# A change to a kernel

A Trainium2 kernel in raw Bass. Each change is traced through the code before it is run; then its result is given, and at the end why.

## The inputs

From the reference program:

~~~python
D_MODEL = 1024
BATCH = 1
SEQ = 512
DEPTH = 2
CHUNK = 64
MIX_WIDTH = D_MODEL
ATT_HEADS = 8
ATT_HEAD_DIM = 64
ATT_WIDTH = ATT_HEADS * ATT_HEAD_DIM
LEFT_CHUNKS = 8
BAND = (LEFT_CHUNKS + 1) * CHUNK
REL_CLIP = 256
RET_HEADS = 4
RET_HEAD_DIM = 128
RET_WIDTH = RET_HEADS * RET_HEAD_DIM
SPLIT_WIDTHS = (ATT_WIDTH, ATT_WIDTH, ATT_WIDTH, ATT_WIDTH,
                RET_WIDTH, RET_WIDTH, RET_WIDTH, RET_WIDTH)
IN_WIDTH = sum(SPLIT_WIDTHS)
EPS = 1e-6
ROPE_BASE = 10000.0
NEG_INF = -1e30
DEPTH_2 = 1
D_MIX = D_MODEL
N_MIXERS = 4
GROUP_W = D_MIX // N_MIXERS
HEAD_DIM = 64
N_HEADS_GROUP = GROUP_W // HEAD_DIM
QK_SCALE = HEAD_DIM ** -0.5
POOL_WINDOWS = (2, 4, 8, 16)
POOL_CH = GROUP_W // len(POOL_WINDOWS)
MAX_WINDOW = 16
RWKV_DECAY_LORA = 64
RWKV_A_LORA = 64
RWKV_GATE_LORA = 128
RWKV_COLS = 3 * GROUP_W + RWKV_DECAY_LORA + RWKV_A_LORA + RWKV_GATE_LORA
RWKV_GN_EPS = 64e-5
GLA_GATE_LORA = 16
GLA_GATE_TAU = 16.0
GLA_COLS = 4 * GROUP_W + GLA_GATE_LORA
def setup_inputs(seed=0):
    out = dict(first_inputs(seed))
    for name, value in second_inputs(seed + 1).items():
        if name != "x":
            out[name + "_2"] = value
    return out
def setup_inputs(seed=0):
    import zlib
    import numpy as np
    out = dict(_drawn_inputs(seed))
    spreads = {}
    factors = {'rel_bias': 6.771,
     'pool_b_2': 8.0,
     'rwkv_w2_2': 2.879,
     'rwkv_k_k_2': 15.825,
     'rwkv_ln_w_2': 2.683,
     'rwkv_ln_b_2': 29.314}
    for name, (base, spread) in spreads.items():
        noise = np.random.default_rng([zlib.crc32(name.encode()), seed]).standard_normal(out[name].shape)
        drawn = base * np.exp(spread * noise) if base else spread * noise
        out[name] = __import__('jax').numpy.asarray(drawn.astype(out[name].dtype))
    for name, factor in factors.items():
        out[name] = (out[name] * factor).astype(out[name].dtype)
    return out
~~~

## The kernel

This version passes the check below. Parts that the changes do not touch are left out, as marked.

~~~python
import itertools
import math
from contextlib import ExitStack
import concourse.bass as bass
import numpy as np
from concourse import mybir
F32 = mybir.dt.float32
F32R = mybir.dt.float32r
I32 = mybir.dt.int32
ALU = mybir.AluOpType
ACT = mybir.ActivationFunctionType
AX_X = mybir.AxisListType.X
P = 128
SEQ = 512
D = 1024
KT = D // P
TT = SEQ // P
CHUNK = 64
CLIP = 256
ATT_HEADS, ATT_DIM = 8, 64
# ... lines 21 to 25 left out
FT = D_FF // P
G = 256
UNIT = 1024
RAW = 4
SPLIT = 3
BANKS = 8
LEVELS = (64, 32, 16, 8, 4, 2, 1)
ORDER = (32, 16, 8, 4, 2, 1, 64, 128, 256)
# ... lines 34 to 37 left out
FFN_NORM, MIX_NORM, LAST_NORM = (2, 4), 3, 6
MID_NORM = FFN_NORM[0]
GAINS = ("gain0", "gain1", "final norm_ffn1", "norm_mix", "norm_ffn2", "final_gain", "norm_final")
NEXT_NORM = {0: 1, 1: MID_NORM, 2: MIX_NORM, 3: 4, 4: LAST_NORM}
# ... lines 42 to 48 stand in the diff
FILL_STEPS = (2, 1, 1, 1) * 4
OUT_STEPS = ((0, 1, 0), (0, 1, 1), (1, 1, 0), (0, 0, 0), (0, 0, 1), (1, 1, 1), (1, 0, 0), (1, 0, 1))
# ... lines 51 to 75 left out
        self.sems, self.count, self.at, self.bank = {}, {}, {}, {}
# ... lines 77 to 80 left out
            self.sems[name] = self.ctx.enter_context(self.nc.semaphore(name.replace(" ", "_")))
# ... lines 82 to 85 left out
    def of(self, name, *key):
        if self.known is None:
            return self.sem(name), 1
        name, value = self.known[(name, *key)]
        return self.sem(name), value
class Engine:
    def __init__(self, e, signals):
        self.e, self.signals, self.last, self.seen = e, signals, None, {}
    def up(self, name, *key, by=1):
        s, sem = self.signals, SHARED_BY.get(name, name)
        s.count[sem] = s.count.get(sem, 0) + by
        s.at[(name, *key)] = self.last = (sem, s.count[sem])
        return s.sem(sem), by
    def mark(self, name, *key):
        if self.last:
            self.signals.at[(name, *key)] = self.last
    def before(self):
        return self.signals.sem(self.last[0]), self.last[1]
    def wait_ge(self, sem, value):
        if value > self.seen.get(sem.name, 0):
            self.seen[sem.name] = value
            self.e.wait_ge(sem, value)
def unit_order(t):
    order = []
# ... lines 110 to 123 left out
    order += mixer_tiles(0, 1)
    order += mixer_tiles(10, 12, 11, 13) + mixer_group(0)
    order += mixer_tiles(14, 16, 15, 17) + [t["w_mix_ga"]]
# ... lines 127 to 133 stand in the diff
        self.nc, self.names, self.at, self.end = nc, names, -(-at // 32) * 32, end
    def room(self, name, *shape, dt=F32):
        self.names[name] = self.names.get(name, 0) + 1
        size = -(-int(np.prod(shape)) * 4 // 32) * 32
        assert self.at + size <= self.end, (name, self.at + size, self.end)
        h = self.nc.alloc_sbuf_tensor_at(f"sb_{name}_{self.names[name]}", [P, *shape], dt, offset=self.at)
        self.at += size
        return h[(slice(None),) * (1 + len(shape))]
class Memory:
    def __init__(self, nc, ctx):
        names = {}
        region = lambda at, end: Region(nc, names, at, end)
        stay = region(nc.sbuf_base, nc.sbuf_usable_end // 32 * 32)
        end = stay.end
# ... lines 148 to 169 left out
        self.banks = [ctx.enter_context(nc.psum_tensor(f"bank{i}", [P, 512], F32)) for i in range(BANKS)]
# ... lines 171 to 205 left out
        m.gate, m.up = r.room("gate", 2, SEQ), r.room("up", 2, SEQ)
        return m
    def mixers(self, region, rotary_at, xg_at, phase_at, end):
        m = self.mix = Stage()
        r = region(phase_at, end)
        m.mixer = r.room("mixer", N_MIXER)
        m.rows = r.room("rows", 2, G)
# ... lines 213 to 221 stand in the diff
            kq, c2 = r.room(f"kq_{name}", 2, 2, SEQ), r.room(f"c_{name}", 2, SEQ)
            k2, q2 = kq[:, 0], kq[:, 1]
# ... lines 224 to 243 left out
        m.tokA, m.tokB = r.room("tokA", TT, 512), r.room("tokB", TT, 512)
# ... lines 245 to 255 left out
        r = region(factors_at, kept_at)
        m.X, m.XT, m.AT = (r.room(n, 4, TT * P) for n in ("X", "XT", "AT"))
        at_AT = r.at - 4 * 4 * TT * P
# ... lines 259 to 265 stand in the diff
        m.U = flat(m.kkE).rearrange("p (a b) -> p a b", b=G)
    def columns(self, name):
        at, n = COLS[name]
        return self.cols[:, at:at + n]
    def col(self, name, i, rows=slice(0, P)):
        if name == GAINS[MID_NORM]:
            return self.mid_gain[:, i:i + 1]
        at = COLS[name][0] + i
        return self.cols[rows, at:at + 1]
    def table(self, name):
        at, n = MIXER[name]
# ... lines 277 to 287 left out
def tiles(ap):
    return ap.rearrange("p (a b) -> p a b", b=P)
# ... lines 290 to 295 left out
    at = slice(m, 2 * m) if right else slice(0, m)
# ... lines 297 to 306 left out
def blk(i):
    return slice(i * P, (i + 1) * P)
# ... lines 309 to 315 left out
def tensor_engine(e, s, mem, units):
    p, of, bank = Engine(e, s), s.of, s.bank
    banks, x = mem.banks, mem.x
    emptied, held, turn, used = [None] * BANKS, set(), [0], [0]
    def take(key, freed_by):
        i = turn[0] % BANKS
        while i in held:
            turn[0] += 1
            i = turn[0] % BANKS
        turn[0] += 1
        if emptied[i]:
            p.wait_ge(*of(*emptied[i]))
        bank[key], emptied[i] = i, freed_by
        return i
    def group(out, pairs, *signal):
        for n, (lhsT, rhs) in enumerate(pairs):
            made = e.matmul(out, lhsT, rhs, start=n == 0, stop=n == len(pairs) - 1)
        if signal:
            made.then_inc(*p.up(*signal))
    def transposes(i, blocks, *signal):
        for n, in_ in enumerate(blocks):
            made = e.transpose(banks[i][:, blk(n)], in_, mem.ident)
        made.then_inc(*p.up(*signal))
    def next_unit():
        n = used[0]
        used[0] += 1
        p.wait_ge(*of("weights split", n))
        width, slot = units[n].shape[-1], n % SPLIT
        return n, mem.w_high[:, slot, 0:width], mem.w_low[:, slot, 0:width]
    def three_passes(out, w, v, first, last):
        e.matmul(out, w[0], v[0], start=first, stop=False)
        e.matmul(out, w[0], v[1], start=False, stop=False)
        return e.matmul(out, w[1], v[0], start=False, stop=last)
    def feature_major(key, freed_by, n_units, k_tiles, rhs, made):
        i, k = take(key, freed_by), 0
        held.add(i)
        for _ in range(n_units):
            n, high, low = next_unit()
            for j in range(high.shape[-1] // P):
                if made(k):
                    p.wait_ge(*of(*made(k)))
                last = three_passes(banks[i][:, :], (high[:, blk(j)], low[:, blk(j)]), rhs(k), k == 0,
                                    k == k_tiles - 1)
                k += 1
            last.then_inc(*p.up("weights used", n))
        p.mark(*key)
        held.discard(i)
    def feature_steps(key, freed_by, k_tiles, rhs, made):
        i = take(key, freed_by)
        held.add(i)
        n, high, low = next_unit()
        for k in range(k_tiles):
            p.wait_ge(*of(*made(k)))
            last = three_passes(banks[i][:, :], (high[:, blk(k)], low[:, blk(k)]), rhs(k), k == 0, k == k_tiles - 1)
# ... lines 370 to 376 left out
    def token_major(name, key, pieces, norm):
# ... lines 378 to 380 left out
        for u in range(KT // 2):
            n, high, low = next_unit()
            step = 0
            for j in range(2):
                k, c = 2 * u + j, slice(j * 512, (j + 1) * 512)
                for t, i in enumerate(out):
                    a = (mem.xg_high[:, k, blk(t)], mem.xg_low[:, k, blk(t)])
                    last = three_passes(banks[i][:, :], a, (high[:, c], low[:, c]), k == 0, k == KT - 1)
# ... lines 389 to 448 left out
        for _ in token_major("rv", n, 1, n):
# ... lines 450 to 475 left out
        for _ in beside:
# ... lines 477 to 542 left out
        for _ in filling:
# ... lines 544 to 570 left out
        order = [(what, f) for f in range(FT) for what in ("gate", "up")]
# ... lines 572 to 583 left out
    def mixers():
# ... lines 585 to 597 left out
        def linear_attention(name, fill):
# ... lines 599 to 606 left out
            def scores(n):
                size, x2 = ORDER[n], m.E2[n % 2]
                p.wait_ge(*of("factors", name, n))
                if size <= 64:
                    two = [take(("pairs", name, n, k), ("pairs taken", name, n, k)) for k in range(2)]
                    for g in range(2):
                        for t in range(TT):
                            for k, i in enumerate(two):
                                et, at = x2[64 * k:64 * k + 64, g, blk(t)], g * G + t * 64
                                made = e.matmul(banks[i][:, at:at + 64].rearrange("p (n c) -> p n c", c=size), et,
                                                halves(et, size, True), start=True, stop=True)
                                if g and t == TT - 1:
                                    made.then_inc(*p.up("pairs", name, n, k))
# ... lines 620 to 637 left out
            last = len(ORDER) - 1
            for half in range(2):
                i = take(("mixed", name, half), ("mixed landed", name, half))
                p.wait_ge(*of("near done", name))
                p.wait_ge(*of("far", name, last, 3))
# ... lines 643 to 659 left out
        def gla_steps():
# ... lines 661 to 666 left out
            for f in range(2):
                i = take(("gla gate", f), ("gla sized", f))
                p.wait_ge(*of("gla a landed"))
# ... lines 670 to 682 left out
        def rwkv_steps():
            for f in range(8):
                projected("rwkv", f, "rwkv landed", f)
                yield
        def operand_steps():
            yield
            for f in range(2):
                for what, r in (("sigma", slice(0, 64)), ("a gate", slice(64, 128))):
                    i = take((what, f), (what, f))
                    p.wait_ge(*of("rwkv tanh"))
# ... lines 693 to 700 left out
            for half in range(2):
                i = take(("gate out", half), ("g tok", half))
                p.wait_ge(*of("rwkv sigmoid"))
# ... lines 704 to 715 left out
            for t in range(TT):
                for f in range(2):
                    at = 4 * t + 2 * f
# ... lines 719 to 725 stand in the diff
                next(projections)
            elif n < 3:
                next(values_g)
                next(projections)
            elif n < 6:
                next(projections)
                if n > 3:
                    next(projections, None)
# ... lines 734 to 741 stand in the diff
        inverse(m)
        p.mark("TensorE at", "recurrence")
        recurrence(m)
    def inverse(m):
# ... lines 746 to 768 left out
        def side_products():
            for h in HEADS:
# ... lines 771 to 774 left out
                p.wait_ge(*of("tokB", TT - 1))
# ... lines 776 to 782 left out
        for size in (2, 4, 8, 16, 32):
            half_of = lambda ap, right, size=size: lambda t: halves(ap[:, blk(t)], size, right)
            compact = lambda b, t, size=size: b[:, t * 64:(t + 1) * 64].rearrange("p (n c) -> p n c", c=size)
            def product(h):
                p.wait_ge(*of("below", size, h))
                p.wait_ge(*of("X made", size, h))
                per_tile(("Pm product", size, h), ("Pm", size, h), tile_of(m.CT[:, h % 2, :]), tile_of(m.X[:, h, :]),
                         whole)
            def updates(h):
                p.wait_ge(*of("Pm", size, h))
                p.wait_ge(*of("XT made", size, h))
# ... lines 794 to 808 left out
        for _ in side:
            pass
        for h in HEADS:
            p.wait_ge(*of("Gv", h))
            p.wait_ge(*of("XT made", 64, h))
            per_tile(("W1 product", h), ("W1", h), tile_of(m.XT[:, h, :]),
                     lambda t: m.Gv[:, h, t * 64:(t + 1) * 64], cols64)
            r = slice(64 * (h % 2), 64 * (h % 2) + 64)
# ... lines 817 to 843 stand in the diff
        for c in range(n_chunks):
            t, r = c // 2, slice(64 * (c % 2), 64 * (c % 2) + 64)
            i = take(("carried", c), ("U", c))
# ... lines 847 to 851 left out
            if c % 2 == 0:
                o = take(("rwkv out", t), ("rwkv out landed", t))
                held.add(o)
            for f in range(2):
# ... lines 856 to 862 stand in the diff
                for f in range(2):
                    lo, hi = blk(f), slice(G + f * P, G + (f + 1) * P)
                    group(banks[i][:, lo], [(m.tokA[r, t, hi], m.tokB[r, t, hi]),
                                            (m.tokB[r, t, lo], m.U[r, t, lo])], "S step", c)
            if c % 2 == 1:
                p.wait_ge(*of("U", c))
                p.wait_ge(*of("M_rb", 3))
                for h in HEADS:
# ... lines 871 to 873 left out
                    made = e.matmul(banks[o][:, o_cols], m.M_rb[:, h, blk(t)], m.U[:, t, o_cols], start=False,
                                    stop=True, skip_group_check=True)
                made.then_inc(*p.up("rwkv out", t))
# ... lines 877 to 901 stand in the diff
        transposes(i, [m.y_tok["rwkv"][:, t, blk(f)] for f in range(2)], "turned y", "rwkv", t)
    p.wait_ge(*of("ones"))
# ... lines 904 to 910 left out
def vector_engine(e, s, mem, units):
    v, of, x = Engine(e, s), s.of, mem.x
    done, used = [0], [0]
    def bank(*key):
        return mem.banks[s.bank[key]]
    def tt(out, a, b, op, *signal):
        v.wait_ge(*v.before())
        e.tensor_tensor(out, a, b, op).then_inc(*v.up(*signal))
# ... lines 919 to 921 left out
    def stt(out, a, scalar, b, op0, op1, *signal):
        v.wait_ge(*v.before())
        e.scalar_tensor_tensor(out=out, in0=a, scalar=scalar, in1=b, op0=op0, op1=op1).then_inc(*v.up(*signal))
# ... lines 925 to 927 left out
    def reduce(out, in_, *signal):
        v.wait_ge(*v.before())
        e.tensor_reduce(out, in_, AX_X, ALU.add).then_inc(*v.up(*signal))
    def scan(out, data, *signal):
        v.wait_ge(*v.before())
        e.tensor_tensor_scan(out, mem.table("restart"), data, 0.0, ALU.mult, ALU.add).then_inc(*v.up(*signal))
# ... lines 934 to 938 left out
    def fence(*key):
        v.mark("VectorE at", *key)
        for name in ("TensorE at", "ScalarE at", "GpSimdE at"):
            if s.known and (name, *key) in s.known:
                v.wait_ge(*of(name, *key))
    def split_through(end):
        while done[0] < min(end, len(units)):
# ... lines 946 to 948 left out
            v.wait_ge(*of("weights high", n))
            tt(mem.w_low[:, slot, 0:width], mem.raw[:, n % RAW, 0:width],
               mem.w_high[:, slot, 0:width].bitcast(F32), ALU.subtract, "weights split", n)
    def use(n=1):
        for _ in range(n):
            split_through(used[0] + SPLIT)
            used[0] += 1
    def xg_low(norm, f):
        v.wait_ge(*of("xg high", norm, f))
# ... lines 958 to 1000 left out
    def layers_normed(f):
        v.wait_ge(*of("mid ready"))
        stt(x[:, f, :], x[:, f, :], mem.col("final_gain", f), mem.inv_mid, ALU.mult, ALU.mult, *STEP)
# ... lines 1004 to 1009 stand in the diff
        if NEXT_NORM[n] != LAST_NORM:
# ... lines 1011 to 1028 left out
        for part in (part1, part2, part3):
            stt(m.angle, m.turns, -part, m.angle, ALU.mult, ALU.add, *STEP)
        ts(m.angle, m.angle, math.pi * (1 - 1e-7), -math.pi * (1 - 1e-7), ALU.min, ALU.max, "angle")
    def layer(n):
# ... lines 1033 to 1069 left out
        for _ in product("rv", 1):
# ... lines 1071 to 1087 left out
        for _ in beside:
# ... lines 1089 to 1097 left out
        def turn_output(t):
            part = (slice(None), slice(None), blk(t))
            v.wait_ge(*of("ret high", n, t))
            tt(m.ret_low[part], tiles(bank("turned y", n, t)[:, :]), m.ret_high[part].bitcast(F32), ALU.subtract,
               "ret low", n, t)
        def filler():
# ... lines 1104 to 1150 left out
        for _ in filling:
# ... lines 1152 to 1166 left out
        last = len(OUT_STEPS) - 1
# ... lines 1168 to 1194 left out
    def mixers():
# ... lines 1196 to 1281 left out
        q2, k2, c2, _ = m.operands["hgrn"]
        low = m.E2[0]
        for f in range(2):
            use()
            v.wait_ge(*of("hgrn q", f))
            tt(q2[:, f, :], bank("hgrn q", f)[:, :], mem.inv_rms, ALU.mult, "hgrn q landed", f)
            use()
            v.wait_ge(*of("hgrn k", f))
            tt(k2[:, f, :], bank("hgrn k", f)[:, :], mem.inv_rms, ALU.mult, "hgrn k landed", f)
            v.wait_ge(*of("hgrn silu", f))
            v.wait_ge(*of("hgrn sigmoid", f))
# ... lines 1293 to 1297 left out
        v.wait_ge(*of("hgrn logs"))
        tt(c2, c2, low, ALU.add, *STEP)
        def gla_steps():
            q2, k2, c2, v2 = m.operands["gla"]
            for f in range(2):
                use()
                v.wait_ge(*of("gla q", f))
# ... lines 1305 to 1307 left out
                v.wait_ge(*of("gla k", f))
# ... lines 1309 to 1311 left out
            v.wait_ge(*of("gla a", 0))
            tt(m.ga[0:16, :], bank("gla a", 0)[0:16, :], mem.inv_rms[0:16, :], ALU.mult, "gla a landed")
            for f in range(2):
                v.wait_ge(*of("gla gate", f))
                ts(c2[:, f, :], bank("gla gate", f)[:, :], mem.col("gla_b", f), 0.0, ALU.add, ALU.min, "gla low", f)
            yield
            v.wait_ge(*of("gla logs"))
            tt(flat(c2), flat(c2), flat(v2[:, 0:2, :]), ALU.subtract, *STEP)
            yield
        values_h, others, values_g = value_steps("hgrn"), gla_steps(), value_steps("gla")
# ... lines 1322 to 1332 left out
        def rwkv_steps():
            for f in range(8):
                shifted = m.shifted[:, f % 2, :]
                use()
                v.wait_ge(*of("rwkv", f))
                if f >= 2:
                    v.wait_ge(*of("rwkv own", f - 2))
                tt(shifted, bank("rwkv", f)[:, :], mem.inv_rms, ALU.mult, "rwkv landed", f)
                v.wait_ge(*of("rwkv own", f))
                stt(m.mixed[:, f, 1:], shifted[:, 0:SEQ - 1], mem.col("rwkv_mu", f), m.mixed[:, f, 1:],
                    ALU.mult, ALU.add, "rwkv mixed", f)
                yield
        rr, rk, kk, eI = m.mixed[:, 0:2, :], m.mixed[:, 2:4, :], m.bI, m.rE
        def operand_steps():
            yield
            norms = small[:, 176:192]
            v.wait_ge(*of("key norm"))
            ts(norms, bank("key norm")[:, 0:16], 1e-24, None, ALU.max, ALU.bypass, "key floored")
            yield
            v.wait_ge(*of("sigma", 1))
            for f in range(2):
                scan(m.cum[:, f, :], m.sigma[:, f, :], "sigma summed", f)
            tt(m.tmp, m.cum, m.sigma, ALU.subtract, "sigma before")
            for f in range(2):
                v.wait_ge(*of("key turned", f))
                stt(kk[:, f, :], rk[:, f, :], mem.col("rwkv_k_k", f), bank("key turned", f)[:, :], ALU.mult, ALU.mult,
                    "key scaled", f)
            yield
            v.wait_ge(*of("a gate", 1))
            v.wait_ge(*of("rwkv exps"))
            tt(m.kkE, kk, m.tmp, ALU.mult, *STEP)
            tt(m.bI, kk, m.a_gate, ALU.mult, *STEP)
            stt(m.bI, m.bI, -1.0, eI, ALU.mult, ALU.mult, *STEP)
            yield
            for f in range(2):
                ts(m.tmp[:, f, :], m.a_gate[:, f, :], 1.0, mem.col("rwkv_k_a", f), ALU.subtract, ALU.mult, *STEP)
                stt(rk[:, f, :], m.tmp[:, f, :], 1.0, rk[:, f, :], ALU.add, ALU.mult, *STEP)
                stt(m.sigma[:, f, :], rr[:, f, :], mem.col("rwkv_r_k", f), rk[:, f, :], ALU.mult, ALU.mult, *STEP)
            yield
# ... lines 1372 to 1378 stand in the diff
                finish_hgrn()
                next(projections)
            elif n < 3:
                next(values_g)
                next(projections)
            elif n < 6:
                next(projections)
                if n > 3:
# ... lines 1387 to 1393 stand in the diff
        recurrence(m)
    def inverse(m, finish_gla):
        fence("inverse")
# ... lines 1397 to 1399 left out
        def first_pairs(what, ap, h, mask, *signal):
            v.wait_ge(*of(what + " product", h))
            v.wait_ge(*v.before())
            e.copy_predicated(tiles(ap), over_tiles(mask).bitcast(I32), tiles(bank(what, h)[:, :])).then_inc(*v.up(*signal))
# ... lines 1404 to 1421 left out
        for size in (2, 4, 8, 16, 32):
            def update(what, ap, right, h):
                part = halves(ap, size, right)
# ... lines 1425 to 1434 left out
        for _ in side:
            pass
        for h in HEADS:
            r = slice(64 * (h % 2), 64 * (h % 2) + 64)
            v.wait_ge(*of("W2T product", h))
            ts(m.W2T[r, :, h // 2, :], tiles(bank("W2T product", h)[r, :]), 1.0, None, ALU.mult, ALU.bypass, "W2T", h)
    def recurrence(m):
        fence("recurrence")
# ... lines 1443 to 1460 stand in the diff
            per_head = lambda ap: ap.unsqueeze(2).to_broadcast([P, 4, 64])
            v.wait_ge(*of("rwkv out landed", t))
# ... lines 1463 to 1468 left out
            v.wait_ge(*of("rwkv root", t))
            recip(var, var, *STEP)
            tt(heads(out), heads(out), per_head(var), ALU.mult, *STEP)
            v.wait_ge(*of("gate ready"))
# ... lines 1473 to 1479 stand in the diff
        n_chunks = SEQ // CHUNK
        for c in range(n_chunks):
            t, r = c // 2, slice(64 * (c % 2), 64 * (c % 2) + 64)
# ... lines 1483 to 1489 stand in the diff
                v.wait_ge(*of("faded", c))
# ... lines 1491 to 1493 left out
            if c % 2 == 1:
                for _ in finishing:
                    pass
                finishing = finish_tile(t)
# ... lines 1498 to 1505 stand in the diff
            pass
        for f in range(KT):
            if f % 4 == 0:
                use()
            v.wait_ge(*of("mix last", f))
# ... lines 1511 to 1529 left out
def scalar_engine(e, s, mem, units, t):
    a, of, x = Engine(e, s), s.of, mem.x
    done, used = [0], [0]
    def bank(*key):
        return mem.banks[s.bank[key]]
    def act(out, in_, *signal, func=ACT.Identity, scale=1.0, bias=0.0, accum=None):
        if a.last:
            a.wait_ge(*a.before())
        e.activation(out, in_, func, bias=bias, scale=scale, accum_out=accum).then_inc(*a.up(*signal))
    STEP = ("ScalarE step",)
    def fence(*key):
        a.mark("ScalarE at", *key)
        for name in ("TensorE at", "VectorE at", "GpSimdE at"):
            if s.known and (name, *key) in s.known:
                a.wait_ge(*of(name, *key))
    def split_through(end):
        while done[0] < min(end, len(units)):
# ... lines 1547 to 1549 left out
            a.wait_ge(s.loads(f"weights {n % RAW}"), 16 * (n // RAW + 1))
            if n >= SPLIT:
                a.wait_ge(*of("weights used", n - SPLIT))
            act(mem.w_high[:, n % SPLIT, 0:width], mem.raw[:, n % RAW, 0:width], "weights high", n)
    def use(n=1):
        for _ in range(n):
            split_through(used[0] + SPLIT)
            used[0] += 1
    def x_made(norm, f):
        if norm == 0:
            a.wait_ge(s.loads(f"x load {f}"), 16)
        else:
            a.wait_ge(*of("out added", BEFORE_NORM[norm], f))
# ... lines 1563 to 1570 left out
        before = TIME_BEFORE.get(norm)
# ... lines 1572 to 1605 left out
    def added(n, f):
# ... lines 1607 to 1640 left out
        for _ in product("rv", 1):
# ... lines 1642 to 1658 left out
        for _ in beside:
# ... lines 1660 to 1718 left out
        for _ in filling:
# ... lines 1720 to 1728 left out
        last = len(OUT_STEPS) - 1
# ... lines 1730 to 1749 left out
    def mixers():
# ... lines 1751 to 1754 left out
        def linear_attention(name, fill):
            q2, k2, c2, v2 = m.operands[name]
            fill(0)
            def factor(n):
# ... lines 1759 to 1761 left out
                scale = 1.0 if name == "hgrn" else 1.0 / 16
# ... lines 1763 to 1797 left out
        def value_steps(name):
            for u in range(KT // 2):
                use()
                if u == KT // 2 - 1:
                    a.wait_ge(*of("v", name))
                    for i in range(TT):
                        act(m.operands[name][3][:, i, :], bank("v", name, i)[:, :], "v landed by S", name, i,
                            scale=mem.inv_rms_t[:, i:i + 1])
# ... lines 1806 to 1809 left out
        q2, k2, c2, _ = m.operands["hgrn"]
        low = m.E2[0]
        for f in range(2):
            use()
            a.wait_ge(*of("hgrn q landed", f))
            act(q2[:, f, :], q2[:, f, :], "hgrn silu", f, func=ACT.Silu)
            use()
            a.wait_ge(*of("hgrn k landed", f))
# ... lines 1818 to 1822 left out
        def gla_steps():
# ... lines 1824 to 1830 left out
            for f in range(2):
                a.wait_ge(*of("gla low", f))
# ... lines 1833 to 1838 left out
        values_h, others, values_g = value_steps("hgrn"), gla_steps(), value_steps("gla")
        def fill_hgrn(n):
            if n == 0:
# ... lines 1842 to 1844 left out
                for f in range(2):
                    for r in (slice(0, 64), slice(64, 128)):
                        a.wait_ge(*of("pool out", f, r.start))
                        act(m.y_pool[r, f, :], bank("pool out", f, r.start)[r, :], "y pool", f, r.start,
                            scale=mem.col("pool_scale", f, r), bias=small[r, 168 + f:169 + f])
# ... lines 1850 to 1856 left out
        def rwkv_steps():
            for f in range(8):
                use()
                a.wait_ge(*of("rwkv landed", f))
                a.wait_ge(*of("kept"))
                act(m.mixed[:, f, :], m.shifted[:, f % 2, :], "rwkv own", f, scale=small[:, 100 + f:101 + f])
                yield
        def operand_steps():
            a.wait_ge(*of("rwkv mixed", 7))
            act(m.mixed[0:64, 6, :], m.mixed[0:64, 6, :], "rwkv tanh", func=ACT.Tanh)
            act(m.mixed[:, 7, :], m.mixed[:, 7, :], "rwkv sigmoid", func=ACT.Sigmoid)
            a.wait_ge(*of("xg read", MIX_NORM))
            for f in range(2):
                act(m.kI[:, f, :], m.mixed[:, 2 + f, :], "key squares", func=ACT.Square, scale=mem.col("rwkv_k_k", f))
            yield
            for f in range(2):
                for what, out, bias in (("sigma", m.sigma, "rwkv_w0"), ("a gate", m.a_gate, "rwkv_a0")):
                    a.wait_ge(*of(what + " in", f))
                    act(out[:, f, :], bank(what, f)[:, :], what, f, func=ACT.Sigmoid, bias=mem.col(bias, f))
            a.wait_ge(*of("key norm"))
            a.wait_ge(*of("key inverse"))
            act(heads(flat(m.kI)), small[:, 176:192].unsqueeze(2).to_broadcast([P, 16, 64]), "key spread")
            yield
            for half in range(2):
                a.wait_ge(*of("gate out", half))
                act(m.g_tok[:, 2 * half:2 * half + 2, :], groups_of(bank("gate out", half)[:, :], G),
                    "g tok", half)
            yield
            a.wait_ge(*of("sigma before"))
            act(m.eB, m.cum, *STEP, func=ACT.Exp, scale=-HALF_E)
            act(m.rE, m.cum, *STEP, func=ACT.Exp, scale=HALF_E)
            act(m.tmp, m.tmp, "rwkv exps", func=ACT.Exp, scale=-HALF_E)
            yield
            yield
# ... lines 1891 to 1897 stand in the diff
                finish_hgrn()
                next(projections)
# ... lines 1900 to 1902 left out
            elif n < 6:
                next(projections)
                if n > 3:
                    next(projections, None)
            else:
# ... lines 1908 to 1918 stand in the diff
        preset("XT", m.XT, "mixed")
        inverse(m, finish_gla)
        recurrence(m)
    def inverse(m, finish_gla):
        fence("inverse")
        for i in range(TT):
            for name, out in (("tokA", m.tokA), ("tokB", m.tokB)):
                a.wait_ge(*of(name + " turned", i))
                act(out[:, i, :], bank(name, i)[:, :], name, i)
        finish_gla()
        def side_products():
            for h in HEADS:
                yield
                a.wait_ge(*of("Gv product", h))
                a.wait_ge(*of("y made", "gla"))
# ... lines 1934 to 1949 left out
        for _ in side:
# ... lines 1951 to 1953 left out
            act(m.W1[:, :, h * 64:(h + 1) * 64], groups_of(bank("W1 product", h)[:, 0:TT * 64], 64), "W1", h)
    def recurrence(m):
# ... lines 1956 to 1970 stand in the diff
            a.wait_ge(*of("rwkv var", i))
# ... lines 1972 to 1978 stand in the diff
        filler, finishing = output_parts(), iter(())
        n_chunks = SEQ // CHUNK
        for c in range(n_chunks):
            if c < n_chunks - 1:
                if c >= 2:
                    a.wait_ge(*of("S", c - 1))
# ... lines 1985 to 1991 stand in the diff
                a.wait_ge(*of("rwkv out", i))
                act(m.y_tok["rwkv"][:, i, :], bank("rwkv out", i)[:, 0:G], "rwkv out landed", i)
                for _ in finishing:
                    pass
                finishing = finish_tile(i)
# ... lines 1997 to 2004 stand in the diff
            pass
# ... lines 2006 to 2026 left out
def gpsimd_engine(e, s, mem, t):
    g, of = Engine(e, s), s.of
    STEP = ("GpSimdE step",)
    def tt(out, a, b, op, *signal):
        if g.last:
            g.wait_ge(*g.before())
        e.tensor_tensor(out, a, b, op).then_inc(*g.up(*signal))
    def fence(*key):
        g.mark("GpSimdE at", *key)
        for name in ("TensorE at", "VectorE at", "ScalarE at"):
            if s.known and (name, *key) in s.known:
                g.wait_ge(*of(name, *key))
# ... lines 2039 to 2095 left out
    def inverse(m):
# ... lines 2097 to 2103 left out
        for size in (2, 4, 8, 16, 32):
            for h in HEADS:
                g.wait_ge(*of("Pm product", size, h))
                if h < 2:
                    g.wait_ge(*of("AT", h + 2))
# ... lines 2109 to 2123 stand in the diff
    layer(0)
    layer(1)
# ... lines 2126 to 2128 left out
def sync_engine(e, s, mem, units, t):
    q, of, x = Engine(e, s), s.of, mem.x
    def load_unit(n):
        if n >= RAW:
            q.wait_ge(*of("weights split", n - RAW))
        e.dma_start(mem.raw[:, n % RAW, 0:units[n].shape[-1]], units[n]).then_inc(s.loads(f"weights {n % RAW}"), 16)
# ... lines 2135 to 2150 left out
        mem, units = Memory(nc, ctx), unit_order(t)
# ... lines 2152 to 2172 left out
        at, n = MIXER[name]
# ... lines 2174 to 2185 left out
def layouts(inputs):
    a = {k: np.asarray(v) for k, v in inputs.items()}
    def tiles(w, m=P):
        k, n = w.shape
        return w.reshape(k // P, P, n // m, m).transpose(2, 1, 0, 3).reshape(n // m, P, -1)
# ... lines 2191 to 2221 left out
    feature_cols = ((0, 256), (1280, 2304), (256, 512), (512, 768), (2304, 2560), (2560, 2816))
    out["w_mix_f"] = np.concatenate([tiles(w[:, lo:hi]) for lo, hi in feature_cols])
# ... lines 2224 to 2232 stand in the diff
    out["gla_w2"] = a["gla_w2_2"][0]
    out["pool_w"] = a["pool_w_2"][0].reshape(2, P, 64).transpose(1, 0, 2)
# ... lines 2235 to 2245 left out
    _, known = program(None)
    nc, _ = program(known)
    got = run_bass_kernel_spmd(nc, [arrays], core_ids=[0]).results[0]["outT"]
    return got.transpose(2, 1, 0).reshape(1, SEQ, D)
~~~

## The check

Each version is built for the chip and then run in the instruction-level simulator with its race detector on. The run must end, and the outputs must be finite and agree with the reference within bounds. A version can fail by a data race, a semaphore race, a deadlock, NaN or inf, wrong values, a read of memory that it has not written, or a refusal by the build. The simulator fills memory that was never written with NaN and refuses most reads of bytes that still belong to an earlier tile.

## Change 1, to the kernel above

~~~diff
--- before.py
+++ after.py
@@ -42,7 +42,9 @@
 BEFORE_NORM = {b: a for a, b in NEXT_NORM.items()}
 TIME_BEFORE = {1: 0, 2: 1, MIX_NORM: 2, 4: MIX_NORM, LAST_NORM: 4}
 ATT_STEPS = [(j, q) for j in range(ATT_HEADS // 2) for q in range(TT)]
-ONE_PART = (2, 4, 6)
+FILLED = 6
+EARLY = (("pool", 0), ("pool", 1), ("hgrn", 0), ("hgrn", 1))
+EARLY_STEPS = (2, 2, 2, 1)
 RET_STEPS = (("s", 0, 0), ("s", 0, 1), ("s", 0, 2), ("s", 0, 3), ("s", 1, 0), ("v", 0), ("s", 1, 1), ("v", 1), ("s", 1, 2),
              ("s", 1, 3), ("v", 2), ("v", 3))
 QK_ORDER = (0, 4, 1, 5, 2, 6, 3, 7)
@@ -127,7 +129,8 @@
     values, projections = mixer_group(1), mixer_tiles(*range(2, 10))
     order += values[0:2] + projections[0:1]
     order += [values[2], projections[1], values[3]] + projections[2:]
-    order += [t["w_mix_out"][f] for f in range(KT)] + [t["w_mix_out_rwkv"][u] for u in range(2)]
+    order += [t["w_mix_out"][f] for f in range(KT // 2)]
+    order += [t["w_mix_out_late"][y, u] for y in range(2) for u in range(2)]
     return order + feed_forward(1)
 class Region:
     def __init__(self, nc, names, at, end):
@@ -213,9 +216,18 @@
         m.lora = r.room("lora", 2, G)
         m.gla_w2 = r.room("gla_w2", G)
         m.pool_w = r.room("pool_w", 2, 64)
+        pool_at = r.at
         m.y_pool = r.room("y_pool", 2, SEQ)
-        m.ga = r.room("ga", SEQ)
+        high_at = r.at
+        m.hgrn_high = r.room("hgrn_high", 2, SEQ, dt=F32R)
+        m.ga = region(high_at, end).room("ga", SEQ)
+        hgrn_at = r.at
         m.y_tok = {name: r.room(f"y_{name}", TT, G) for name in ("hgrn", "rwkv", "gla")}
+        m.pool_high = region(hgrn_at + 4 * TT * G, end).room("pool_high", 2, SEQ, dt=F32R)
+        m.pool_low, m.hgrn_low = (region(at, end).room(name, 2, SEQ, dt=F32R)
+                                  for at, name in ((pool_at, "pool_low"), (hgrn_at, "hgrn_low")))
+        m.early = [(m.pool_high[:, f, :], m.pool_low[:, f, :]) for f in range(2)]
+        m.early += [(m.hgrn_high[:, f, :], m.hgrn_low[:, f, :]) for f in range(2)]
         first_at = r.at
         m.operands = {}
         for name in ("hgrn", "gla"):
@@ -259,7 +271,7 @@
         m.CT = r.room("CT", 2, TT * P)
         m.W1 = region(at_AT, kept_at).room("W1", TT, G)
         r = region(y_at, kept_at)
-        m.y_high, m.y_low = (r.room(part, KT, SEQ, dt=F32R) for part in ("y_high", "y_low"))
+        m.y_high, m.y_low = (r.room(part, 4, SEQ, dt=F32R) for part in ("y_high", "y_low"))
         m.offset = r.room("offset", TT, G)
         free_k = flat(m.kI)
         m.S, m.S1, *m.fades = (tiles(free_k[:, n * 256:(n + 1) * 256]) for n in range(4))
@@ -719,7 +731,22 @@
                     group(banks[i][:, at:at + 2], [(m.sigma[:, f, blk(t)], mem.table("same_head")[:, 0:P:64])],
                           "bonus in")
             yield
-        projections, operand_prep = rwkv_steps(), operand_steps()
+        def early_outputs():
+            for f in range(KT):
+                i = take(("early out", f), ("early added", f))
+                if f % 2 == 0:
+                    n, high, low = next_unit()
+                for k in range(4):
+                    p.wait_ge(*of("y low", *EARLY[k]))
+                    c = blk(4 * (f % 2) + k)
+                    last = three_passes(banks[i][:, :], (high[:, c], low[:, c]), m.early[k], k == 0, k == 3)
+                if f % 2:
+                    last.then_inc(*p.up("weights used", n))
+                    p.mark("early out", f)
+                else:
+                    last.then_inc(*p.up("early out", f))
+                yield
+        projections, operand_prep, early = rwkv_steps(), operand_steps(), early_outputs()
         def fill_gla(n):
             if n == 0:
                 next(values_g)
@@ -734,8 +761,17 @@
                 if n == 5:
                     p.mark("xg read", MIX_NORM)
             else:
+                for _ in range(EARLY_STEPS[n - 6]):
+                    next(early)
                 next(operand_prep)
+            if n == 4:
+                for f in range(2):
+                    i = take(("turned y", "hgrn", f), ("y low", "hgrn", f))
+                    p.wait_ge(*of("y made", "hgrn"))
+                    transposes(i, [m.y_tok["hgrn"][:, t, blk(f)] for t in range(TT)], "turned y", "hgrn", f)
         linear_attention("gla", fill_gla)
+        for _ in early:
+            pass
         for _ in operand_prep:
             pass
         p.mark("TensorE at", "inverse")
@@ -817,27 +853,29 @@
             per_tile(("W2T product", h), ("W2T", h), lambda t: m.tokA[:, t, h * 64:(h + 1) * 64],
                      tile_of(m.XT[:, h, :]), lambda b, t: b[r, blk(t)])
     def recurrence(m):
-        for name in ("hgrn", "gla"):
-            for f in range(2):
-                i = take(("turned y", name, f), ("y low", name, f))
-                p.wait_ge(*of("y made", name))
-                transposes(i, [m.y_tok[name][:, t, blk(f)] for t in range(TT)], "turned y", name, f)
-        y_signal = [("y low", "pool", 0), ("y low", "pool", 1), ("y low", "hgrn", 0), ("y low", "hgrn", 1),
-                    ("y low", "gla", 0), ("y low", "gla", 1)]
+        for f in range(2):
+            i = take(("turned y", "gla", f), ("y low", "gla", f))
+            p.wait_ge(*of("y made", "gla"))
+            transposes(i, [m.y_tok["gla"][:, t, blk(f)] for t in range(TT)], "turned y", "gla", f)
+        def late_product(key, f, freed_by, y_done, first_k):
+            if f % 4 == 0:
+                late[0] = next_unit()
+            n, high, low = late[0]
+            i = take((key, f), freed_by)
+            for k in range(2):
+                p.wait_ge(*of(*y_done[k]))
+                c = blk(2 * (f % 4) + k)
+                last = three_passes(banks[i][:, :], (high[:, c], low[:, c]),
+                                    (m.y_high[:, first_k + k, :], m.y_low[:, first_k + k, :]), k == 0, k == 1)
+            if f % 4 == 3:
+                last.then_inc(*p.up("weights used", n))
+                p.mark(key, f)
+            else:
+                last.then_inc(*p.up(key, f))
+        late = [None]
         def output_parts():
             for f in range(KT):
-                i = take(("mix out", f), ("mix added", f))
-                held.add(i)
-                n, high, low = next_unit()
-                for k in range(6):
-                    p.wait_ge(*of(*y_signal[k]))
-                    last = three_passes(banks[i][:, :], (high[:, blk(k)], low[:, blk(k)]),
-                                        (m.y_high[:, k, :], m.y_low[:, k, :]), k == 0, k == 5)
-                    if k == 2:
-                        yield
-                last.then_inc(*p.up("weights used", n))
-                p.mark("mix out", f)
-                held.discard(i)
+                late_product("mix out", f, ("mix added", f), [("y low", "gla", k) for k in range(2)], 0)
                 yield
         filler = output_parts()
         n_chunks = SEQ // CHUNK
@@ -856,7 +894,8 @@
                 made = e.matmul(banks[o][r, blk(f)], m.rE[:, f, 64 * c:64 * c + 64], m.S[:, f, :],
                                 start=f == 0, stop=False, skip_group_check=True)
             made.then_inc(*p.up("S read", c))
-            next(filler, None)
+            if c < FILLED:
+                next(filler)
             if c < n_chunks - 1:
                 i = take(("S step", c), ("S", c + 1))
                 p.wait_ge(*of("U", c))
@@ -877,25 +916,11 @@
                 held.discard(o)
                 if t:
                     finish_tile(m, t - 1)
-            if c not in ONE_PART:
-                next(filler, None)
         for _ in filler:
             pass
         finish_tile(m, TT - 1)
         for f in range(KT):
-            if f % 4 == 0:
-                n, high, low = next_unit()
-            i = take(("mix last", f), ("out added", MIX_NORM, f))
-            p.wait_ge(*of("y low", "rwkv", TT - 1))
-            for k in range(2):
-                c = blk(2 * (f % 4) + k)
-                last = three_passes(banks[i][:, :], (high[:, c], low[:, c]),
-                                    (m.y_high[:, 6 + k, :], m.y_low[:, 6 + k, :]), k == 0, k == 1)
-            if f % 4 == 3:
-                last.then_inc(*p.up("weights used", n))
-                p.mark("mix last", f)
-            else:
-                last.then_inc(*p.up("mix last", f))
+            late_product("mix last", f, ("out added", MIX_NORM, f), [("y low", "rwkv", TT - 1)] * 2, 2)
     def finish_tile(m, t):
         i = take(("turned y", "rwkv", t), ("y low", "rwkv", t))
         p.wait_ge(*of("rwkv gated", t))
@@ -1004,6 +1029,10 @@
     def rounded_low(low, value, high, *key):
         v.wait_ge(*of("y high", *key))
         tt(low, value, high.bitcast(F32), ALU.subtract, "y low", *key)
+    def weighed_low(low, high, name, f):
+        v.wait_ge(*of("y high", name, f))
+        stt(low, bank("turned y", name, f)[:, :], mem.col(name + "_norm", f), high.bitcast(F32), ALU.mult, ALU.subtract,
+            "y low", name, f)
     def added(n, f, factor):
         v.wait_ge(*of("out", n, f))
         stt(x[:, f, :], bank("out", n, f)[:, :], factor, x[:, f, :], ALU.mult, ALU.add, "out added", n, f)
@@ -1372,7 +1401,16 @@
             tt(m.kI, rk, eI, ALU.mult, *STEP)
             tt(m.rE, rr, m.eB, ALU.mult, "rE")
             yield
-        projections, operand_prep = rwkv_steps(), operand_steps()
+        def early_outputs():
+            use()
+            yield
+            for f in range(KT):
+                if f % 2 and f < KT - 1:
+                    use()
+                v.wait_ge(*of("early out", f))
+                tt(x[:, f, :], x[:, f, :], bank("early out", f)[:, :], ALU.add, "early added", f)
+                yield
+        projections, operand_prep, early = rwkv_steps(), operand_steps(), early_outputs()
         def fill_gla(n):
             if n == 0:
                 next(values_g)
@@ -1387,7 +1425,17 @@
                     next(projections, None)
             else:
                 next(operand_prep)
+                for _ in range(EARLY_STEPS[n - 6]):
+                    next(early)
+            if n == 4:
+                for f in range(2):
+                    rounded_low(m.pool_low[:, f, :], m.y_pool[:, f, :], m.pool_high[:, f, :], "pool", f)
+                v.wait_ge(*of("turned y", "hgrn", 1))
+                for f in range(2):
+                    weighed_low(m.hgrn_low[:, f, :], m.hgrn_high[:, f, :], "hgrn", f)
         finish_gla = linear_attention("gla", fill_gla)
+        for _ in early:
+            pass
         for _ in operand_prep:
             pass
         inverse(m, finish_gla)
@@ -1443,18 +1491,14 @@
         small, out_r = mem.small, m.y_tok["rwkv"]
         memset(m.S, 0.0, "S", 0)
         for f in range(2):
-            rounded_low(m.y_low[:, f, :], m.y_pool[:, f, :], m.y_high[:, f, :], "pool", f)
-        for k, (name, f) in enumerate((name, f) for name in ("hgrn", "gla") for f in range(2)):
-            v.wait_ge(*of("y high", name, f))
-            stt(m.y_low[:, 2 + k, :], bank("turned y", name, f)[:, :], mem.col(name + "_norm", f), m.y_high[:, 2 + k, :],
-                ALU.mult, ALU.subtract, "y low", name, f)
+            weighed_low(m.y_low[:, f, :], m.y_high[:, f, :], "gla", f)
         def output_parts():
             for f in range(KT):
-                use()
+                if f % 4 == 0:
+                    use()
                 yield
                 v.wait_ge(*of("mix out", f))
                 tt(x[:, f, :], x[:, f, :], bank("mix out", f)[:, :], ALU.add, "mix added", f)
-                yield
         def finish_tile(t):
             out, squares = out_r[:, t, :], m.U[:, t, :]
             mean, var = small[:, 128 + 8 * t:132 + 8 * t], small[:, 132 + 8 * t:136 + 8 * t]
@@ -1473,7 +1517,7 @@
             tt(out, out, m.g_tok[:, t, :], ALU.mult, *STEP)
             tt(out, out, m.offset[:, t, :], ALU.add, "rwkv gated", t)
             yield
-            part = (slice(None), slice(6, 8), blk(t))
+            part = (slice(None), slice(2, 4), blk(t))
             rounded_low(m.y_low[part], tiles(bank("turned y", "rwkv", t)[:, 0:G]), m.y_high[part], "rwkv", t)
             yield
         filler, finishing = output_parts(), iter(())
@@ -1483,7 +1527,8 @@
             v.wait_ge(*of("carried", c))
             v.wait_ge(*of("W1", 3))
             tt(m.U[r, t, :], bank("carried", c)[r, 0:G], m.W1[r, t, :], ALU.add, "U", c)
-            next(filler, None)
+            if c < FILLED:
+                next(filler)
             if c < n_chunks - 1:
                 v.wait_ge(*of("S step", c))
                 tt(m.S1, tiles(bank("S step", c)[:, 0:G]), m.S, ALU.add, *STEP)
@@ -1498,8 +1543,6 @@
                 if c == n_chunks - 1:
                     next(finishing)
                     next(finishing)
-            if c not in ONE_PART:
-                next(filler, None)
         for _ in filler:
             pass
         for _ in finishing:
@@ -1891,7 +1934,14 @@
             a.wait_ge(*of("bonus in"))
             act(small[:, 112:128], bank("bonus")[:, 0:16], "bonus")
             yield
-        projections, operand_prep = rwkv_steps(), operand_steps()
+        def early_outputs():
+            use()
+            yield
+            for f in range(KT):
+                if f % 2 and f < KT - 1:
+                    use()
+                yield
+        projections, operand_prep, early = rwkv_steps(), operand_steps(), early_outputs()
         def fill_gla(n):
             if n == 0:
                 next(values_g)
@@ -1908,11 +1958,22 @@
                 next(operand_prep)
                 if n == 6:
                     bend_gate("gla")
+                for _ in range(EARLY_STEPS[n - 6]):
+                    next(early)
+            if n == 4:
+                for f in range(2):
+                    act(m.pool_high[:, f, :], m.y_pool[:, f, :], "y high", "pool", f)
+                for f in range(2):
+                    a.wait_ge(*of("turned y", "hgrn", f))
+                    act(m.hgrn_high[:, f, :], bank("turned y", "hgrn", f)[:, :], "y high", "hgrn", f,
+                        scale=mem.col("hgrn_norm", f))
         def preset(name, out, behind):
             a.wait_ge(*(of(behind, "gla", len(ORDER) - 1) if name == "X" else of(behind, "gla", 1)))
             for h in HEADS:
                 act(tiles(out[:, h, :]), over_tiles(mem.ident), name + " preset")
         finish_gla = linear_attention("gla", fill_gla)
+        for _ in early:
+            pass
         for _ in operand_prep:
             pass
         preset("X", m.X, "factors read")
@@ -1956,15 +2017,12 @@
         fence("recurrence")
         small = mem.small
         for f in range(2):
-            act(m.y_high[:, f, :], m.y_pool[:, f, :], "y high", "pool", f)
-        for k, (name, f) in enumerate((name, f) for name in ("hgrn", "gla") for f in range(2)):
-            a.wait_ge(*of("turned y", name, f))
-            act(m.y_high[:, 2 + k, :], bank("turned y", name, f)[:, :], "y high", name, f,
-                scale=mem.col(name + "_norm", f))
+            a.wait_ge(*of("turned y", "gla", f))
+            act(m.y_high[:, f, :], bank("turned y", "gla", f)[:, :], "y high", "gla", f, scale=mem.col("gla_norm", f))
         def output_parts():
             for f in range(KT):
-                use()
-                yield
+                if f % 4 == 0:
+                    use()
                 yield
         def finish_tile(i):
             var = small[:, 132 + 8 * i:136 + 8 * i]
@@ -1972,7 +2030,7 @@
             act(var, var, "rwkv root", i, func=ACT.Sqrt, scale=1.0 / 64, bias=GN_EPS)
             yield
             yield
-            part = (slice(None), slice(6, 8), blk(i))
+            part = (slice(None), slice(2, 4), blk(i))
             a.wait_ge(*of("turned y", "rwkv", i))
             act(m.y_high[part], tiles(bank("turned y", "rwkv", i)[:, 0:G]), "y high", "rwkv", i)
             yield
@@ -1985,7 +2043,8 @@
                 for f in range(2):
                     act(m.fades[c % 2][:, f, :], mem.table("same_head"), "faded", c,
                         scale=m.eB[:, f, 64 * c + 63:64 * c + 64])
-            next(filler, None)
+            if c < FILLED:
+                next(filler)
             next(finishing, None)
             if c % 2 == 1:
                 i = c // 2
@@ -1997,8 +2056,6 @@
                 if c == n_chunks - 1:
                     next(finishing)
                     next(finishing)
-            if c not in ONE_PART:
-                next(filler, None)
         for _ in filler:
             pass
         for _ in finishing:
@@ -2109,15 +2166,17 @@
                     below(size, h + 2)
                 elif size < 32:
                     below(2 * size, h - 2)
-    def recurrence(m):
-        fence("recurrence")
         bonus = mem.small[:, 112:128]
+        g.wait_ge(*of("y made", "gla"))
+        g.wait_ge(*of("tokB", TT - 1))
         for i in range(TT):
             tt(heads(m.offset[:, i, :]), heads(m.tokB[:, i, G:]),
                bonus[:, 4 * i:4 * i + 4].unsqueeze(2).to_broadcast([P, 4, 64]), ALU.mult, *STEP)
         tt(m.offset, m.offset, over_tiles(m.rows[:, 1, :]), ALU.add, *STEP)
         tt(m.offset, m.offset, m.g_tok, ALU.mult, *STEP)
         tt(m.g_tok, m.g_tok, over_tiles(m.rows[:, 0, :]), ALU.mult, "gate ready")
+    def recurrence(m):
+        fence("recurrence")
         pool_squares(NEXT_NORM[MIX_NORM])
     e.dma_start(mem.shared, t["shared"]).then_inc(s.loads("shared tables"), 16)
     e.dma_start(mem.layers[0].positions, t["positions"]).then_inc(s.loads("shared tables"), 16)
@@ -2224,9 +2283,9 @@
     out["w_mix_ga"] = tiles(np.pad(w[:, 3328:], ((0, 0), (0, P - 16))))[0]
     out["w_mix_tok"] = np.concatenate([groups(w[:, 768:1280]), groups(w[:, 2816:3328])])
     w = a["w_out_2"][0]
-    out["w_mix_out"] = tiles(np.concatenate([w[0:512], w[768:1024]]))
-    out["w_mix_out_rwkv"] = tiles(w[512:768], 512).reshape(2, P, 2, 4, P).transpose(
-        0, 1, 3, 2, 4).reshape(2, P, UNIT)
+    out["w_mix_out"] = tiles(w[0:512]).reshape(KT // 2, 2, P, 512).transpose(0, 2, 1, 3).reshape(KT // 2, P, UNIT)
+    out["w_mix_out_late"] = np.stack([tiles(w[lo:lo + 256], 512).reshape(2, P, 2, 4, P).transpose(
+        0, 1, 3, 2, 4).reshape(2, P, UNIT) for lo in (768, 512)])
     out["rows"] = np.stack([np.broadcast_to(a[k][0], (P, G)) for k in
                             ("rwkv_ln_w_2", "rwkv_ln_b_2")], axis=1)
     out["lora"] = np.stack([np.concatenate([a["rwkv_w2_2"][0], a["rwkv_a2_2"][0]]), a["rwkv_g2_2"][0]], 1)
~~~

### Trace

1. Hunks in order.
- Constants: `ONE_PART` goes; `FILLED`, `EARLY`, `EARLY_STEPS` come.
- `unit_order`: 4 `w_mix_out` units, then 4 `w_mix_out_late`.
- Memory: `hgrn_high` lies over `ga`, `pool_high` over `y_tok["rwkv"]`, `pool_low` over `y_pool`, `hgrn_low` over `y_tok["hgrn"]`; `y_high` and `y_low` shrink from KT to 4 tiles.
- TensorE: `early_outputs`, the hgrn turn at n == 4, and `late_product`.
- VectorE: `weighed_low`, `early_outputs`, lows at n == 4, tile slice 2:4.
- ScalarE: the same generators, highs at n == 4.
- GpSimd: the offset and gate work moves before the recurrence fence.
- Host: weight layouts.

2. Units. TensorE takes early units at f = 0, 2, 4, 6, so 4. `late_product` takes one at f = 0 and 4 for each of two keys, so 4 more. VectorE and ScalarE call `use()` once at the start and at f = 1, 3, 5, so 4, then 2 in `output_parts`; with 2 for the last product the total is 8. The counts agree.

3. Weight slots. `use()` for unit u splits through u+2 and needs `"weights used", u - 1`. The first call splits E1 and E2, and the call at f = 1 needs E0 used, which TensorE signals at its f = 1 in fill 6. The weights themselves form no cycle.

4. Layout bytes. `y_pool` is 2·512·4 = 4096 bytes. `hgrn_high` is 4096 and `ga` 2048 at the same start. `pool_high` starts at `hgrn_at + 4*TT*G` = +4096, exactly the rwkv tile. Is `ga` still read when `hgrn_high` is written? ScalarE waits for `"turned y", "hgrn", f`, which TensorE issues after the `gla gate` matmuls; the Trainium skill's TensorE page says that matmuls complete in program order. This closes.

5. `hgrn_low` over `y_tok["hgrn"]`: VectorE first waits for `"turned y", "hgrn", 1`, the last transpose that reads it. `pool_low` over `y_pool`: VectorE waits for `"y high", "pool", f` and writes in place elementwise. `pool_high` is read by early products ahead of `p.mark("TensorE at", "inverse")`, while `rwkv out landed` is written only in the recurrence. These close on the printed lines.

6. Host layout. `w_mix_out` holds two output tiles per unit, each with 4 k blocks of 128, and TensorE reads `blk(4 * (f % 2) + k)`. The k order is w rows 0:512, pool then hgrn, as `EARLY`. The late stack is rows 768 (gla) then 512 (rwkv), as `first_k` 0 and 2. The late indices `2 * (f % 4) + k` match the old form.

7. Filler counts in the recurrence: 6 of the 8 TensorE parts are pulled in c = 0..5, and the rest by `for _ in filler`. VectorE trails by one yield. No exhausted generator is hit by a bare `next`.

8. Banks in the fills. `take` rotates over 8 banks and waits for the release of the previous tenant. Early products are finished within a step, so no hold is needed for their writes. The question is whether a release can lie behind something that TensorE has yet to produce.
TensorE at fill 6 runs `next(early)` twice, f = 0 and f = 1, then `next(operand_prep)`, which reaches the bare first `yield`. VectorE at fill 6 runs `next(operand_prep)` (bare yield), then two early steps: the first is `use()` and `yield`, the second adds f = 0. So `"early added", 1` is not issued in fill 6.

9. VectorE at fill 7 calls `next(operand_prep)` first. That step is `v.wait_ge(*of("key norm"))`, then `"key floored"`. Only afterwards does `next(early)` add f = 1. VectorE's own stream therefore puts `"early added", 1` behind `"key norm"`.

10. TensorE between early 1 and `key norm`. Let early 1 have bank b. One `scores` call separates fill 6 from fill 7; with size <= 64 it takes two banks, `("pairs", name, n, k)` for k in 0, 1: b+1, b+2. Fill 7 takes early 2 at b+3 and early 3 at b+4. Then `operand_steps` resumes and takes sigma 0 at b+5, a gate 0 at b+6, sigma 1 at b+7, and a gate 1 at b+8, which is b modulo 8. `take` then emits a wait on `("early added", 1)`.

11. Could `key norm` come before that take? TensorE's first operand step is only `yield`, and the four gate takes head the second step. The `key norm` matmul lies in lines left out. Both the ScalarE step, which reads the four gates and then waits for `"key norm"`, and the printed start of the TensorE step place it after the gates. Even with a `scores` call that takes one bank, the `key norm` take itself would be the eighth and land on b.

12. Could fewer takes occur? The loop body that calls `scores` and `fill` is left out. A fill without any scoring between would leave seven takes and no wrap, but fills are numbered with the factors, and nine factors with `fill(0)` ahead match a four-entry `EARLY_STEPS`. A held bank would only bring the wrap sooner.

13. The cycle: TensorE waits at a gate 1 for `"early added", 1`; VectorE waits for `"key norm"`, which TensorE issues later. ScalarE waits for `"a gate in", 1` in its second operand step and adds no release. GpSimd cannot release the bank. The old code had no bank awaiting a late VectorE add here.

14. Remaining places. GpSimd's moved block waits for `"y made", "gla"` and `"tokB", TT - 1`; `bonus` and `g_tok` come from ScalarE steps ahead of ScalarE's `tokB` acts. `offset` sits just after the halved `y_low`, and what lies there during the inverse depends on unseen offsets. The x adds follow the projections' reads.

15. Forecast: the bank rotation in fill 7 closes a wait cycle between TensorE and VectorE on every schedule, ahead of any effect of the moved GpSimd writes. The weak point is the unseen loop and key norm lines.

Verdict before the run: it deadlocks (chance of passing: 27 in 100).

### Result

The version deadlocked.

~~~text
DeadlockException: Deadlock detected!
simulate(): machine quiescent with 9 timeline(s) still parked — deadlock:
  Core 0: PE waits for DVE, DVE waits for PE.
  Core 0: PE is stuck at I-6041 (Matmult, kernel.py:344): early_added (Sem180) is 1 and must be >= 2. DVE I-10925 (TensorTensor, kernel.py:943) would add 1, but comes 5 instructions after I-10918, where DVE is stuck; 6 more instructions would add to it.
  Core 0: DVE is stuck at I-10918 (EventSemaphore, just before kernel.py:946): rwkv_operands_by_T (Sem120) is 3 and must be >= 12. PE I-6041 (Matmult, kernel.py:344) would add 1, but PE is stuck at it; 30 more instructions would add to it.
  Core 0: ACT is stuck at I-14049 (EventSemaphore, just before kernel.py:1581): rwkv_operands_by_T (Sem120) is 3 and must be >= 4. PE I-6041 (Matmult, kernel.py:344) would add 1, but PE is stuck at it; 30 more instructions would add to it.
  Core 0: PL is stuck at I-15029 (EventSemaphore, just before kernel.py:2090): rwkv_operands_by_V (Sem178) is 16 and must be >= 17. DVE I-10919 (TensorScalarPtr, kernel.py:946) would add 1, but comes 1 instruction after I-10918, where DVE is stuck; 6 more instructions would add to it.
  Core 0: SP is stuck at I-15526 (DMACopy, kernel.py:2193): weights_split (Sem130) is 178 and must be >= 179. DVE I-10922 (TensorTensor, kernel.py:943) would add 1, but comes 3 instructions after I-10918, where DVE is stuck; 72 more instructions would add to it.
~~~

## Trying a fix

Steps 8 to 13 found it. PE waits for early_added (Sem180) to reach 2 with rwkv_operands_by_T at 3, so at a gate 1; DVE needs 12 for key norm. TensorE alone runs `next(early)` before `next(operand_prep)`; this repair gives it the order of the other two engines.

~~~diff
--- before.py
+++ after.py
@@ -762,7 +762,7 @@
                     p.mark("xg read", MIX_NORM)
             else:
+                next(operand_prep)
                 for _ in range(EARLY_STEPS[n - 6]):
                     next(early)
-                next(operand_prep)
             if n == 4:
                 for f in range(2):
~~~

After early 1, two pairs banks, four gates and key norm make seven takes, so early 2 is the first to need that bank. VectorE then adds early 1 after key norm without needing early 2. The risk is fill 8: the unseen far products and gate out might wrap onto early 3, whose add follows a weight split. The moved GpSimd writes over unseen offsets are a second risk. Chance of passing: 72 in 100.

The patched version deadlocked.

~~~text
DeadlockException: Deadlock detected!
simulate(): machine quiescent with 13 timeline(s) still parked — deadlock:
  Core 0: DVE waits for ACT, ACT waits for PE, PE waits for DVE.
  Core 0: DVE is stuck at I-10966 (EventSemaphore, just before kernel.py:943): rwkv_operands_by_S (Sem236) is 19 and must be >= 20. ACT I-14104 (Activation, kernel.py:1581) would add 1, but comes 5 instructions after I-14096, where ACT is stuck; 17 more instructions would add to it.
  Core 0: ACT is stuck at I-14096 (EventSemaphore, just before kernel.py:1581): pairs (Sem116) is 58 and must be >= 60. PE I-6139 (Matmult, kernel.py:344) would add 1, but PE is stuck at it; 1 more instruction would add to it.
[cut]
~~~

### A second try, on top of the first

The first fault is gone, and another one that it hid shows. ACT waits for pairs at 60 with 58 counted; PE is held ahead of the last two by DVE. DVE waits for rwkv_operands_by_S at 20, likely `rwkv exps` in fill 9, which ACT issues later. By fill 8 TensorE has made early 0 to 5, but VectorE, one `yield` behind, has added only 0 to 4. Early 5 is added after `rwkv exps`, so a score take on that bank likely closes the ring. This repair releases every early bank in the fill that takes it, before another scoring call: drop the lagging `yield` on VectorE and, for the weights, ScalarE, and do six parts in fill 6, where VectorE's operand step is a bare `yield`.

~~~diff
--- before.py
+++ after.py
@@ -45,5 +45,5 @@
 FILLED = 6
 EARLY = (("pool", 0), ("pool", 1), ("hgrn", 0), ("hgrn", 1))
-EARLY_STEPS = (2, 2, 2, 1)
+EARLY_STEPS = (6, 0, 0, 0)
 RET_STEPS = (("s", 0, 0), ("s", 0, 1), ("s", 0, 2), ("s", 0, 3), ("s", 1, 0), ("v", 0), ("s", 1, 1), ("v", 1), ("s", 1, 2),
              ("s", 1, 3), ("v", 2), ("v", 3))
@@ -1404,5 +1404,4 @@
         def early_outputs():
             use()
-            yield
             for f in range(KT):
                 if f % 2 and f < KT - 1:
@@ -1937,5 +1936,4 @@
         def early_outputs():
             use()
-            yield
             for f in range(KT):
                 if f % 2 and f < KT - 1:
~~~

All three engines do parts 0 to 5 in fill 6 and the last two after the attention, so no early add stands behind an operand wait. The six takes fall on the hgrn turns, the pairs of scores 3 and the fill 5 projections, likely all released by then. Unit counts stay at eight. The risks are the last two takes after the mixed banks, and the moved GpSimd writes, which no run has reached. Chance of passing: 66 in 100.

The patched version passed the check.

The pass shows both rings gone; no chip ran it, and no hunk of the second try was tested alone. It cures the order and gives up interleaving early products with fills 7 to 9. TensorE's swap now does nothing: its fill 6 operand step is bare. "no early add stands behind an operand wait" is false: VectorE's `use()` awaits ScalarE's highs, in fill 6 all of them issued after ScalarE's wait for `rwkv mixed`, and the adds of early 6 and 7 come after VectorE's waits for `key norm` and `rwkv exps` in fills 7 and 9. The waits for `key norm` and `rwkv exps` do no harm here, because TensorE too makes parts 6 and 7 only after the attention; the wait for `rwkv mixed` needs of TensorE only products issued by fill 5, before the early takes. The take counts and the second ring's closing take are guesses at left-out lines.

## Why change 1 failed

The rule is in `take`: it waits for the old tenant's release, and that release must not lie behind a wait that needs, directly or through another engine, a product that TensorE issues after the take. The bare `yield` after `use()` put VectorE's adds one part behind TensorE's products, so each fill could end with one early bank still unreleased.

Before the change no early bank was in the rotation, and no take waited for such an add.

The second ring follows the same rule through a third engine. VectorE's fill 9 add of early 5 stood behind its wait for `"rwkv exps"`. ScalarE issues those only after it has read the score products that TensorE was still to make. That the wait in the message is the one for `"rwkv exps"` is inferred from its count. Which bank closed that ring lies in left-out lines; that it was early 5's is likely, and the pass agrees with it.

A chip would hang too: the Trainium skill's page on debugging hangs names unsatisfiable semaphore waits as a cause.

The trace in hindsight. The forecast was right. Steps 8 to 10 and 13 decided it, naming the stuck take, the release it wants and the `key norm` wait. The trace stopped at the first ring; following VectorE's lag on to fill 9 might have raised the second, though its take counts lie in left-out lines.

Step 3 is false in "The first call splits E1 and E2": the `use()` for the unit before E0 already splits through E1, so the first early call splits E2 alone. The finding does not depend on it.

Step 10 relied on the unseen loop for one `scores` call with two takes. The message fits that count; which size was scored there is not shown. Steps 11 and 12 also rested on left-out lines; the 3, 4 and 12 on `rwkv_operands_by_T` settle that the gates precede `key norm`.

Step 14's doubt about `offset` applies to the patched version too, and its simulator run raised nothing.

To carry over. When products that rotate through shared PSUM banks are threaded into existing generator steps, count the takes until each bank returns, and check on the releasing engine that no wait placed before the release needs, directly or through a third engine, a product the TensorE queue issues after that take. Check the weight-split steps of the other engines in the same order, and repeat the count for every later fill.
